# A change to a kernel

A Trainium2 kernel in Tile. Each change is traced through the code before it is run; then its result is given, and at the end why.

## The inputs

From the reference program:

~~~python
D_MODEL = 1024
BATCH = 1
SEQ = 512
DEPTH = 2
HEAD_DIM = 64
A_HEADS = 6
A_PATTERNS = ((128, 1), (512, 4), (2048, 16))
B_HEADS = 5
B_QK_DIM = 32
B_V_DIM = 64
C_HEADS = 5
C_Q_RANK = 192
C_KV_RANK = 128
C_NOPE_DIM = 64
C_ROPE_DIM = 32
C_V_DIM = 64
C_ROPE_THETA = 10000.0
ROPE_THETA = 500000.0
ROPE_FRACTION = 4
IN_COLS = (A_HEADS * HEAD_DIM, A_HEADS * HEAD_DIM, A_HEADS * HEAD_DIM,
           B_HEADS * 2 * B_QK_DIM, B_HEADS * 2 * B_QK_DIM, B_HEADS * B_V_DIM,
           C_Q_RANK, C_KV_RANK, C_ROPE_DIM)
IN_WIDTH = sum(IN_COLS)
MIX_WIDTH = A_HEADS * HEAD_DIM + B_HEADS * B_V_DIM + C_HEADS * C_V_DIM
N_EXPERTS = 16
CAPACITY_FACTOR = 2
EXPERT_FF = 1408
Q_BLOCK = 128
NORM_EPS = 1e-6
SUBLN_EPS = 1e-5
NEG_INF = -1e30
kernel_name = 'hybrid_dilated_diff_mla_ec_encoder'
_drawn_inputs = setup_inputs
def setup_inputs(seed: int = 0) -> dict:
    key = jax.random.key(seed)
    ks = jax.random.split(key, 24)
    f32 = jnp.float32
    def nrm(k, shape, fan_in):
        return jax.random.normal(k, shape, f32) * (fan_in ** -0.5)
    def gain(k, shape):
        return 1.0 + 0.02 * jax.random.normal(k, shape, f32)
    x = jax.random.normal(ks[0], (BATCH, SEQ, D_MODEL), f32)
    offsets = jax.random.randint(ks[1], (BATCH, 1), 0, 1024)
    positions = (jnp.arange(SEQ, dtype=jnp.int32)[None, :] + offsets).astype(jnp.int32)
    return {
        'x': x,
        'positions': positions,
        'attn_norm_g': gain(ks[2], (DEPTH, D_MODEL)),
        'w_in': nrm(ks[3], (DEPTH, D_MODEL, IN_WIDTH), D_MODEL),
        'lam_q1': 0.1 * jax.random.normal(ks[4], (DEPTH, B_QK_DIM), f32),
        'lam_k1': 0.1 * jax.random.normal(ks[5], (DEPTH, B_QK_DIM), f32),
        'lam_q2': 0.1 * jax.random.normal(ks[6], (DEPTH, B_QK_DIM), f32),
        'lam_k2': 0.1 * jax.random.normal(ks[7], (DEPTH, B_QK_DIM), f32),
        'diff_subln_g': gain(ks[8], (DEPTH, B_V_DIM)),
        'mla_q_norm_g': gain(ks[9], (DEPTH, C_Q_RANK)),
        'mla_w_uq': nrm(ks[10], (DEPTH, C_Q_RANK, C_HEADS * (C_NOPE_DIM + C_ROPE_DIM)), C_Q_RANK),
        'mla_kv_norm_g': gain(ks[11], (DEPTH, C_KV_RANK)),
        'mla_w_ukv': nrm(ks[12], (DEPTH, C_KV_RANK, C_HEADS * (C_NOPE_DIM + C_V_DIM)), C_KV_RANK),
        'dil_out_g': gain(ks[13], (DEPTH, A_HEADS * HEAD_DIM)),
        'mla_out_g': gain(ks[14], (DEPTH, C_HEADS * C_V_DIM)),
        'w_out': nrm(ks[15], (DEPTH, MIX_WIDTH, D_MODEL), MIX_WIDTH),
        'ffn_norm_g': gain(ks[16], (DEPTH, D_MODEL)),
        'w_router': nrm(ks[17], (DEPTH, D_MODEL, N_EXPERTS), D_MODEL),
        'w_gate': nrm(ks[18], (DEPTH, N_EXPERTS, D_MODEL, EXPERT_FF), D_MODEL),
        'w_up': nrm(ks[19], (DEPTH, N_EXPERTS, D_MODEL, EXPERT_FF), D_MODEL),
        'w_down': nrm(ks[20], (DEPTH, N_EXPERTS, EXPERT_FF, D_MODEL), EXPERT_FF),
        'final_norm_g': gain(ks[21], (D_MODEL,)),
    }
def setup_inputs(seed=0):
    import zlib
    import numpy as np
    out = dict(_drawn_inputs(seed))
    spreads = {}
    factors = {'lam_q1': 2.934,
     'lam_q2': 7.34,
     'lam_k2': 3.576,
     'diff_subln_g': 4.299,
     'mla_q_norm_g': 4.434,
     'mla_kv_norm_g': 2.698,
     'dil_out_g': 3.372,
     'mla_out_g': 3.927,
     'ffn_norm_g': 3.528,
     'final_norm_g': 2.776}
    for name, (base, spread) in spreads.items():
        noise = np.random.default_rng([zlib.crc32(name.encode()), seed]).standard_normal(out[name].shape)
        drawn = base * np.exp(spread * noise) if base else spread * noise
        out[name] = __import__('jax').numpy.asarray(drawn.astype(out[name].dtype))
    for name, factor in factors.items():
        out[name] = (out[name] * factor).astype(out[name].dtype)
    return out
~~~

## The kernel

This version passes the check below. Parts that the changes do not touch are left out, as marked.

~~~python
import math
from contextlib import ExitStack
import numpy as np
import concourse.bass as bass
import concourse.tile as tile
from concourse import mybir
from concourse.masks import make_identity
from concourse._compat import with_exitstack
F32 = mybir.dt.float32
F32R = mybir.dt.float32r
I32 = mybir.dt.int32
U32 = mybir.dt.uint32
AF = mybir.ActivationFunctionType
ALU = mybir.AluOpType
AX = mybir.AxisListType
PSUM = bass.MemoryType.PSUM
DRAM = bass.MemoryType.DRAM
P = 128
S = 512
D = 1024
L = 2
NT = S // P
KD = D // P
E = 16
FF = 1408
NJ = FF // P
CAP = 64
SLOT = 3072
RING = 3
SEQ = [[0, 1, 2, 3, 4, 7, 8, 9, "s0", 5, 6, *range(10, 16), a, a + 1, "s2", "s1", "hx", *[i for i in range(16, 24) if not a <= i <= a + 1]] for a in (16, 18)]
PAD = 168
AFTER = [[2, 5, 8, 10], [3, 7, 11, 13], [1, 3, 6, 9]]
H_ON = "vvaaaaaa"
L_ON = "ppvvvvvv"
W_AT = [56, 58, 62, 63, 64, 65, 66, 67]
FILL = {65: 3, 66: 3, 67: 6, 68: 6, 69: 6, 70: 3, 71: 3, 72: 3, 73: 3, 74: 3, 75: 3, 76: 3}
LAG = 4
COPY_AT = (1, 3)
KEEP = (12, 13, 14, 15)
A3 = False
WARM_A = (256,)
WARM_AT = 3
WARM_B = (512, 512, 512)
BOTH = "22332222223333" + "33"
def order_out():
    work = []
    for k in range(KD):
        work += [(t, k, "a") for t in range(3)] + [(0, k, "b"), (0, k, "c")]
        if k == KD - 2:
            work += [(1, q, part) for q in range(KD - 1) for part in "bc"]
    work += [(1, KD - 1, "b"), (1, KD - 1, "c")]
    work[-4 if A3 else len(work) : -4 if A3 else len(work)] = [(3, k, "a") for k in (4, 5, 6, 7, 0, 1, 2, 3)]
    ks = {t: [4, 5, 2, 3, 0, 1, 6, 7] for t in (2, 3)}
    for t in map(int, BOTH):
        k = ks[t].pop(0)
        work += [(t, k, "b"), (t, k, "c")]
    return work
XT_ACT = ((3, 1),)
FIRST = 256
PB = 9
RB = 24
SA = 64 ** -0.5
SB = 32 ** -0.5
SC = 96 ** -0.5
BIG = 1.0e30
TWO_PI = 6.283185
INV_A = [1.0, 0.193922758102417, 0.03760603070259094, 0.00729266507551074, 0.001414213445968926,
         0.00027424818836152554, 5.3182957344688475e-05, 1.0313385246263351e-05]
INV_B = [1.0, 0.03760603070259094, 0.001414213445968926, 5.3182957344688475e-05]
INV_C = [1.0, 0.5623413324356079, 0.3162277638912201, 0.17782793939113617, 0.10000000149011612,
# ... lines 71 to 73 left out
SHUF_A = [i ^ 8 if i < 16 else i for i in range(32)]
SHUF_B = [i ^ 4 if i < 8 else i for i in range(32)]
SHUF_C = [i ^ 16 for i in range(32)]
PG_Q, PG_KV, PG_MIX, PG_LAM, PG_WR, PG_FFN, PG_N = 0, 2, 3, 11, 139, 267, 275
CN_INV, CN_MIXS, CN_MIXE, CN_BS, CN_REST, CN_TOK, CN_N = 0, 1, 17, 81, 86, 89, 93
ORDER = [6, 11, 7, 12, 8, 13, 9, 14, 10, 15, 0, 1, 2, 3, 4, 5]
def twelve_bits(v, n):
    out, rest = [], v
    for _ in range(n):
        m, e = math.frexp(rest)
        piece = math.ldexp(math.floor(m * 4096.0), e - 12)
        out.append(piece)
        rest -= piece
    return out
@with_exitstack
def body(ctx, tc, x_in, pos, w_in, w_uq, w_ukv, w_out, w_gate, w_up, w_down, gatt, gfin, params, consts, band, sel, out):
    nc = tc.nc
    cp = ctx.enter_context(tc.tile_pool(name="cp", bufs=1))
    ring = ctx.enter_context(tc.tile_pool(name="ring", bufs=1, reuse_waits="tile"))
    pp = ctx.enter_context(tc.tile_pool(name="pp", bufs=8, space=PSUM))
    dp = ctx.enter_context(tc.tile_pool(name="dp", bufs=1, space=DRAM))
    uid = [0]
    def nm(s):
        uid[0] += 1
        return f"{s}_{uid[0]}"
    def bank():
        return pp.tile([P, 512], F32, tag="ps", name=nm("ps"))
    state = {"extra": None}
    def slot(tag):
        return ring.tile([P, SLOT], F32, tag=tag, name=nm("slot"))
    def load(src):
        v = state["extra"]()
        tc.keep_in_program_order(nc.sync.dma_start(v, src))
        return v
    cn = cp.tile([P, CN_N], F32, name="cn")
    x = cp.tile([P, NT, D], F32, name="x")
    gcol = cp.tile([P, L, KD], F32, name="gcol")
# ... lines 111 to 113 left out
    mhalf = cp.tile([P, 8], F32, name="mhalf")
    nc.vector.memset(mhalf, -0.5)
    ident = cp.tile([P, P], F32, name="ident")
    make_identity(nc, ident)
    ones = cp.tile([P, 1], F32, name="ones")
    nc.vector.memset(ones, 1.0)
    iota = cp.tile([P, P], F32, name="iota")
    tab_d = dp.tile([6, P, S], F32, name="tab_d")
    bst_d = [dp.tile([P, 20, S], F32, name=f"bst_d{l}") for l in range(L)]
    ast_d = [dp.tile([6, P, 3, S], F32, name=f"ast_d{l}") for l in range(L)]
    def power(pool, v, n):
        r = pool.tile([P, 8], F32, tag="rr", bufs=RB, name=nm("r"))[:, :n]
        nc.gpsimd.tensor_tensor(r, v, mhalf[:, :n], op=ALU.pow)
        return r
    def row_rstd(pool, ss, n, eps):
        v = pool.tile([P, 8], F32, tag="rr", bufs=RB, name=nm("v"))[:, :1]
        nc.vector.tensor_scalar(v, ss, 1.0 / n, eps, op0=ALU.mult, op1=ALU.add)
        return power(pool, v, 1)
    def make_angles(pool):
        iota_i = pool.tile([P, S], I32, tag="P", bufs=PB, name="iota_i")[:, :P]
        nc.gpsimd.iota(iota_i, pattern=[[1, P]], base=0, channel_multiplier=0)
        nc.gpsimd.tensor_copy(iota, iota_i)
        sl = pool.tile([P, 6 * P], F32, tag="pt", bufs=4, name="sl")
        nc.sync.dma_start(sl, sel)
        w = [pool.tile([P, S], F32, tag="P", bufs=PB, name=f"tabw{i}").rearrange("p (a b) -> p a b", a=4) for i in range(2)]
        pi, ni = w[0][:, 0].bitcast(I32), w[0][:, 1].bitcast(I32)
        ang, ah, al, f, u, nf = w[0][:, 2], w[0][:, 3], w[1][:, 0], w[1][:, 1], w[1][:, 2], w[1][:, 3]
        for t in range(NT):
            nc.sync.dma_start(pi[32 * t : 32 * t + 32], pos[:, t * P : (t + 1) * P].to_broadcast([32, P]))
        c = twelve_bits(0.5 / math.pi, 3)
        V = nc.vector
        def frac(t):
            yield V.tensor_copy(ni, t)
            yield V.tensor_copy(nf, ni)
            yield V.tensor_sub(t, t, nf)
        def wrap(t):
            yield V.tensor_scalar(nf, t, 0.5, None, op0=ALU.is_gt)
            yield V.tensor_sub(t, t, nf)
            yield V.tensor_scalar(nf, t, -0.5, None, op0=ALU.is_lt)
            yield V.tensor_add(t, t, nf)
        def steps():
            yield tc.keep_in_program_order(V.tensor_copy(ang, pi))
            yield V.tensor_scalar(ang, ang, cn[:, CN_INV : CN_INV + 1], None, op0=ALU.mult)
            yield V.tensor_scalar(ah, ang, 4097.0, None, op0=ALU.mult)
# ... lines 158 to 174 left out
        def sines():
            got = []
            for src, tag in ((f, "w0"), (u, "w1")):
                wide = pool.tile([P, S], F32, tag=tag, name=f"wide_{tag}")
                nc.gpsimd.memset(wide, 0.0)
                for t in range(NT):
                    q = slice(32 * t, 32 * t + 32)
                    nc.scalar.activation(wide[q, t * P : (t + 1) * P], src[q], AF.Sin, scale=TWO_PI)
                got.append(wide)
            return sl, got[0], got[1]
        return steps(), sines
    def make_tables(tabs, sl, cs, sn):
        for i in range(6):
            pt = bank()
            nc.tensor.matmul(pt, sl[:, i * P : (i + 1) * P], cs if i % 2 == 0 else sn, start=True, stop=True)
            q = slice(0, P) if i < 4 else slice(64, 96)
            if i % 2 == 0:
                nc.vector.tensor_scalar(tabs[i][q], pt[q], cn[q, CN_REST + i // 2 : CN_REST + i // 2 + 1], None, op0=ALU.add)
            else:
                nc.vector.tensor_copy(tabs[i][q], pt[q])
            nc.scalar.dma_start(tab_d[i, q], tabs[i][q])
    def attention(l, ap, wk, op):
        lam_init = 0.8 - 0.6 * math.exp(-0.3 * l)
        tab_c = ap.tile([P, 2, S], F32, name="tab_c")
        pg = ap.tile([P, PG_N], F32, name="pg")
        uq0 = ap.tile([P, 480], F32, name="uq0")
        uq1 = tab_c[0:64, 1, :480]
        ukv = ap.tile([P, 5, P], F32, name="ukv")
        cqn2 = ap.tile([P, 2, S], F32, name="cqn")
        krope = ap.tile([P, 2, S], F32R, name="krope")
        vC = ap.tile([P, NT, 320], F32, name="vC")
        vB = ap.tile([P, NT, 320], F32, name="vB")
        lam4 = ap.tile([P, 2], F32, name="lam4")
        ljunk = ap.tile([P, 32], F32, name="ljunk")
        bandt = ap.tile([P, 896], F32, name="bandt")
        vA = ap.tile([P, NT, 384], F32, name="vA")
        for tag, bufs, size in (("P", PB, S), ("st", 4, 4 * S), ("lq", 3, 8), ("lp", 4, 8), ("pad", 1, PAD), ("pt", 4, 4 * S), ("rr", RB, 8), ("w0", 2, S), ("w1", 2, S), ("w2", 2, S), ("w3", 2, S), ("a", 2, E)):
            for _ in range(bufs):
                wk.tile([P, size], F32, tag=tag, bufs=bufs, name=nm("lay"))
        rb = wk.tile([P, S], F32, tag="P", bufs=PB, name="rb")
        xh = op.tile([P, KD, S], F32R, tag="big", name="xh")
        xl = [wk.tile([P, 4, S], F32R, tag="st", bufs=4, name=nm("xl")) for _ in range(2)]
        def pump(n):
            for _ in range(n):
                next(steps, None)
# ... lines 220 to 232 left out
        def fetch():
            if len(loaded) < len(plan):
                c0, n, _ = plan[len(loaded)]
                v = slot(f"s{(len(loaded) + 2) % RING}")[:, : KD * n].rearrange("p (k f) -> p k f", k=KD)
                cuts = (0, 128, n) if not loaded else (0, n)
                for a, b in zip(cuts, cuts[1:]):
                    nc.sync.dma_start(v[:, :, a:b], w_in[l, :, c0 + a : c0 + b].rearrange("(k p) f -> p k f", p=P))
                loaded.append(v)
# ... lines 241 to 251 left out
        def weigh(i):
            if i < len(chunks):
                gi, cols, ks = chunks[i]
                for a, m in cols:
                    v = loaded[gi][:, ks[0] : ks[-1] + 1, a : a + m]
                    g = gcol[:, l, ks[0] : ks[-1] + 1].unsqueeze(2).to_broadcast([P, len(ks), m])
                    tc.keep_in_program_order(nc.gpsimd.tensor_tensor(v, v, g, op=ALU.mult))
        def split(i):
            gi, cols, ks = chunks[i]
            if i > 0 and chunks[i - 1][0] != gi and gi + 2 >= len(loaded):
                fetch()
            n = sum(m for _, m in cols)
            w = wk.tile([P, 2 * KD * P], F32R, tag="pt", bufs=4, name=nm("w"))[:, : 2 * len(ks) * n].rearrange("p (c k f) -> p c k f", c=2, k=len(ks))
# ... lines 265 to 272 left out
        def turn_x(t):
            for h in range(2):
                pt = bank()
                for k in range(4):
                    nc.tensor.transpose(pt[:, k * P : (k + 1) * P], x[:, t, (h * 4 + k) * P : (h * 4 + k + 1) * P], ident)
                pv = pt.rearrange("p (k s) -> p k s", k=4)
                hv = xh[:, h * 4 : h * 4 + 4, t * P : (t + 1) * P]
                nc.scalar.copy(hv, pv)
                nc.vector.tensor_tensor(xl[h][:, :, t * P : (t + 1) * P], pv, hv.bitcast(F32), op=ALU.subtract)
        def row_norms():
            ss = wk.tile([P, 8], F32, tag="rr", bufs=RB, name=nm("ss"))[:, :NT]
            for t in range(NT):
                junk = wk.tile([P, D], F32, tag="pt", bufs=4, name=nm("junk"))
                nc.scalar.activation(junk, x[:, t, :], AF.Square, accum_out=ss[:, t : t + 1])
            v = wk.tile([P, 8], F32, tag="rr", bufs=RB, name=nm("v"))[:, :NT]
            nc.vector.tensor_scalar(v, ss, 1.0 / D, 1e-6, op0=ALU.mult, op1=ALU.add)
            return power(wk, v, NT)
        def spread(r):
            b = bank()
            for t in range(NT):
                nc.tensor.matmul(b[:, t * P : (t + 1) * P], r[:, t : t + 1].to_broadcast([P, P]), ident, start=True, stop=True)
            nc.scalar.copy(rb, b)
# ... lines 295 to 306 left out
        def get_lam():
            for i in range(2):
                a = PG_LAM + 64 * i
                tc.keep_in_program_order(nc.vector.tensor_mul(ljunk, pg[:, a : a + 32], pg[:, a + 32 : a + 64]))
                nc.vector.tensor_reduce(lam4[:, i : i + 1], ljunk, axis=AX.X, op=ALU.add)
            nc.scalar.activation(lam4, lam4, AF.Exp)
            nc.vector.tensor_sub(neglam, lam4[:, 1:2], lam4[:, 0:1])
            nc.vector.tensor_scalar(neglam, neglam, lam_init, None, op0=ALU.subtract)
            tc.keep_in_program_order(nc.vector.tensor_mul(mixg, pg[:, PG_MIX : PG_MIX + 8], cn[:, CN_MIXS + 8 * l : CN_MIXS + 8 * l + 8]))
        def rope(ps, dst, lo, hi, cos, sin, scale, shuf):
            raw = wk.tile([P, S], F32, tag="w0", name=nm("raw"))
            nc.vector.scalar_tensor_tensor(raw[lo:hi], ps, scale, rb[lo:hi], op0=ALU.mult, op1=ALU.mult)
            sw = wk.tile([P, S], F32, tag="w1", name=nm("sw"))
            nc.vector.stream_shuffle(sw[lo:hi], raw[lo:hi], shuf)
            rc = wk.tile([P, S], F32, tag="w2", name=nm("rc"))
            nc.gpsimd.tensor_tensor(rc[lo:hi], raw[lo:hi], cos[lo:hi], op=ALU.mult)
            nc.vector.tensor_tensor(sw[lo:hi], sw[lo:hi], sin[lo:hi], op=ALU.mult)
            nc.vector.tensor_tensor(dst, rc[lo:hi], sw[lo:hi], op=ALU.add)
        cqn = [cqn2[:, 0], tab_c[0:64, 0], cqn2[:, 1]]
        neglam = cp.tile([P, 1], F32, tag="neglam", name=nm("neglam"))
        mixg = cp.tile([P, KD], F32, tag="mixg", name=nm("mixg"))
        sq, cqr = {}, {}
        tabs = []
        def post_c(i, m):
            def go(b):
                n = min(m, 64) if i == 1 else m
                sq[i] = wk.tile([P, S], F32, tag="P", bufs=PB, name=nm("sq"))
                cqr[i] = wk.tile([P, S], F32, tag="P", bufs=PB, name=nm("cqr"))
                nc.vector.tensor_tensor(cqr[i][:n], b[:n], rb[:n], op=ALU.mult)
                nc.scalar.activation(sq[i][:n], cqr[i][:n], AF.Square)
                if i == 1:
                    roped = wk.tile([P, S], F32, tag="w3", name=nm("roped"))[64:96]
                    rope(b[64:96], roped, 64, 96, tabs[4], tabs[5], 1.0, SHUF_C)
                    nc.scalar.copy(krope[64:96, 0], roped)
                    nc.vector.tensor_tensor(krope[64:96, 1], roped, krope[64:96, 0].bitcast(F32), op=ALU.subtract)
            return go
        def c_sums():
            ps = bank()
            for t in range(NT):
                q = slice(t * P, (t + 1) * P)
                nc.tensor.matmul(ps[:, t : t + 1], sq[0][:, q], ones, start=True, stop=False)
                nc.tensor.matmul(ps[:, t : t + 1], sq[1][:64, q], ones[:64], start=False, stop=True)
                nc.tensor.matmul(ps[:, 4 + t : 5 + t], sq[2][:, q], ones, start=True, stop=True)
            v = wk.tile([P, 8], F32, tag="rr", bufs=RB, name=nm("v"))
            nc.vector.tensor_scalar(v[:, 0:4], ps[:, 0:4], 1.0 / 192, 1e-6, op0=ALU.mult, op1=ALU.add)
            nc.vector.tensor_scalar(v[:, 4:8], ps[:, 4:8], 1.0 / 128, 1e-6, op0=ALU.mult, op1=ALU.add)
            sq["r"] = power(wk, v, 8)
        def c_scale():
            for i0, i1, parts in ((0, 4, ((0, P, PG_Q), (1, 64, PG_Q + 1))), (4, 8, ((2, P, PG_KV),))):
                b = bank()
                for t in range(NT):
                    nc.tensor.matmul(b[:, t * P : (t + 1) * P], sq["r"][:, i0 + t : i0 + t + 1].to_broadcast([P, P]), ident, start=True, stop=True)
                for i, n, g in parts:
                    nc.vector.scalar_tensor_tensor(cqn[i][:n], cqr[i][:n], pg[:n, g : g + 1], b[:n], op0=ALU.mult, op1=ALU.mult)
        def c_values():
            for t in range(NT):
                pv = bank()
                nc.tensor.matmul(pv[:, :320].rearrange("p (h c) -> p h c", h=5), cqn[2][:, t * P : (t + 1) * P], ukv[:, :, 64:128], start=True, stop=True)
                nc.scalar.copy(vC[:, t, :], pv[:, :320])
        def halves(roped):
            hi = wk.tile([P, S], F32R, tag="P", bufs=PB, name=nm("hi"))
            lo = wk.tile([P, S], F32R, tag="P", bufs=PB, name=nm("lo"))
            nc.scalar.copy(hi, roped)
            nc.vector.tensor_tensor(lo, roped, hi.bitcast(F32), op=ALU.subtract)
            return hi.bitcast(F32), lo.bitcast(F32)
        def post_b(j):
            def go(b):
                roped = wk.tile([P, S], F32, tag="w3", name=nm("roped"))
                rope(b, roped, 0, P, tabs[2], tabs[3], cn[:, CN_BS + j : CN_BS + j + 1], SHUF_B)
                hi, lo = halves(roped)
                for r0, r1 in ((0, P),) if j != 2 else ((0, 64), (64, P)):
                    m0, m1 = 4 * j + r0 // 32, 4 * j + r1 // 32
                    for c, part in enumerate((hi, lo, hi, lo) if m0 < 10 else (hi, hi, lo, lo)):
                        nc.sync.dma_start(bst_d[l][32 * c : 32 * c + 32, m0:m1, :].rearrange("r m s -> m r s"), part[r0:r1])
            return go
        def post_a(j):
            def go(b):
                roped = wk.tile([P, S], F32, tag="w3", name=nm("roped"))
                rope(b, roped, 0, P, tabs[0], tabs[1], -SA if j < 3 else 1.0, SHUF_A)
                for c, part in enumerate(halves(roped)):
                    for i in range(2) if j > 2 else (c,):
                        h = 2 * (j % 3)
                        nc.sync.dma_start(ast_d[l][h : h + 2, 64 * i : 64 * i + 64, 0 if j < 3 else 1 + c, :], part)
            return go
        events = {}
        def at(step, order, fn):
            events.setdefault(step, []).append((order, len(events.get(step, ())), fn))
        def head_A(h):
            st = []
            def prep(n):
                s = wk.tile([P, 4, S], F32R, tag="st", bufs=4, name=nm("sa"))
                nc.gpsimd.dma_start(s[:, 0:3, :], ast_d[l][h])
                st.append(s)
            def score(ps, t, m):
                for c in range(2):
                    nc.tensor.matmul(ps, st[0][:, 0, t * P : (t + 1) * P], st[0][:, 1 + c, :], start=(c == 0), stop=(c == 1))
            return prep, score, True, 1, vA[:, :, h * 64 : h * 64 + 64]
        def head_B(h):
            st = []
            def prep(n):
                s = wk.tile([P, 4, S], F32R, tag="st", bufs=4, name=nm("st"))
                nc.gpsimd.dma_start(s.rearrange("p (c a) s -> p c (a s)", c=2), bst_d[l].rearrange("p (c a) s -> p c (a s)", c=2)[:, :, 2 * h * S : (2 * h + 2) * S])
                st.append(s)
            def score(ps, t, m):
                nc.tensor.matmul(ps, st[0][:, m, t * P : (t + 1) * P], st[0][:, 2 + m, :], start=True, stop=True)
            return prep, score, False, 2, vB[:, :, h * 64 : h * 64 + 64]
        def head_C(h):
            qk = []
            def prep(n):
                keep = {}
                def stack():
                    qk.append(wk.tile([P, 4, S], F32R, tag="st", bufs=4, name=nm("sc")))
                    nc.gpsimd.dma_start(qk[0][64:96, 2:4], krope[64:96].bitcast(F32))
                def up():
                    bq, bk = bank(), bank()
                    nc.tensor.matmul(bq[0:96], uq0[:, h * 96 : h * 96 + 96], cqn[0], start=True, stop=False)
                    nc.tensor.matmul(bq[0:96], uq1[:, h * 96 : h * 96 + 96], cqn[1], start=False, stop=True)
                    nc.tensor.matmul(bk[0:64], ukv[:, h, 0:64], cqn[2], start=True, stop=True)
                    keep["bq"], keep["k"] = bq, bk
                def out_q():
                    keep["q"] = q = wk.tile([P, S], F32, tag="w2", name=nm("q"))
                    nc.scalar.activation(q[0:96], keep["bq"][0:96], AF.Copy, scale=-SC)
                def hold_k():
                    kr = wk.tile([P, S], F32, tag="w3", name=nm("kr"))
                    nc.scalar.copy(kr[0:64], keep["k"][0:64])
                    keep["k"] = kr
                def out_k():
                    nc.scalar.copy(qk[0][0:64, 2], keep["k"][0:64])
                    nc.vector.tensor_tensor(qk[0][0:64, 3], keep["k"][0:64], qk[0][0:64, 2].bitcast(F32), op=ALU.subtract)
                V = nc.vector if n <= 0 else nc.gpsimd
                def turn_q():
                    keep["sw"] = sw = wk.tile([P, S], F32, tag="w1", name=nm("sw"))
                    nc.vector.stream_shuffle(sw[64:96], keep["q"][64:96], SHUF_C)
                    nc.gpsimd.tensor_tensor(keep["q"][64:96], keep["q"][64:96], tab_c[64:96, 0], op=ALU.mult)
                def mul_q():
                    V.tensor_tensor(keep["sw"][64:96], keep["sw"][64:96], tab_c[64:96, 1], op=ALU.mult)
                def add_q():
                    V.tensor_tensor(keep["q"][64:96], keep["q"][64:96], keep["sw"][64:96], op=ALU.add)
                def split_q():
                    nc.scalar.copy(qk[0][0:96, 0], keep["q"][0:96])
                    V.tensor_tensor(qk[0][0:96, 1], keep["q"][0:96], qk[0][0:96, 0].bitcast(F32), op=ALU.subtract)
# ... lines 448 to 454 left out
            def score(ps, t, m):
                s = qk[0]
                for n, (i, j) in enumerate(((0, 2), (1, 2), (0, 3))):
                    nc.tensor.matmul(ps, s[:96, i, t * P : (t + 1) * P], s[:96, j], start=(n == 0), stop=(n == 2))
# ... lines 459 to 464 left out
        def small():
            return wk.tile([P, 8], F32, tag="rr", bufs=RB, name=nm("sm"))
        def least(ps, mn, t):
            if t is None:
                nc.vector.tensor_reduce(mn, ps, axis=AX.X, op=ALU.min)
            else:
                o0 = 384 - t * P
                nc.vector.tensor_tensor_reduce(out=ps, in0=ps, in1=bandt[:, o0 : o0 + S], scale=1.0, scalar=3.0e38, op0=ALU.add, op1=ALU.min, accum_out=mn)
        def expo(ps, mn, lcol):
            e = wk.tile([P, S], F32, tag="P", bufs=PB, name=nm("P"))
            nc.scalar.activation(e, ps, AF.Exp, bias=mn, scale=-1.0, accum_out=lcol)
            return e
# ... lines 477 to 479 left out
            def scores():
                for m in range(maps):
                    ps.append(bank())
                    score(ps[m], t, m)
            def maxima():
                for m in range(maps):
                    mn.append(small()[:, :1])
                    least(ps[m], mn[m], t if masked else None)
            def exps():
                if maps == 2:
                    ls.append(small()[:, :1])
                for m in range(maps):
                    es.append(expo(ps[m], mn[m], ls[m]))
                keep[n] = es[0]
            def mix():
                nc.vector.reciprocal(ls[1], ls[1])
                nc.vector.scalar_tensor_tensor(ls[1], ls[1], neglam, lcol, op0=ALU.mult, op1=ALU.mult)
                nc.vector.scalar_tensor_tensor(es[0], es[1], ls[1], es[0], op0=ALU.mult, op1=ALU.add)
# ... lines 498 to 510 left out
            def evac():
                bv = b.rearrange("p (k s) -> p k s", k=NT)
                dv = pt[:, :, t * P : (t + 1) * P]
                if True:
                    nc.scalar.copy(dv, bv)
                else:
                    nc.vector.tensor_copy(dv, bv)
            at(n + LAG + 1, 1, evac)
        def values(m, s):
# ... lines 520 to 525 left out
            def copy():
                keep["o"] = oc = wk.tile([P, S], F32, tag="w3", name=nm("oc"))
                nc.scalar.copy(oc, o)
                keep["l"] = l2 = wk.tile([P, 8], F32, tag="lp", bufs=4, name=nm("l2"))
                nc.vector.tensor_mul(l2, lp, lp)
                nc.vector.tensor_mul(l2, l2, cn[:, CN_MIXE + 8 * m : CN_MIXE + 8 * m + 8])
            def back():
                keep["t"] = tk = bank()
                for t in range(NT):
                    nc.tensor.transpose(tk[:, t * P : (t + 1) * P], keep["o"][:, t * P : (t + 1) * P], ident)
            def square():
                keep["q"] = sq_ = wk.tile([P, S], F32, tag="w0", name=nm("sq"))
                nc.scalar.activation(sq_, keep["t"], AF.Square)
            def total():
                ss = wk.tile([P, 8], F32, tag="lp", bufs=4, name=nm("ss"))
                nc.vector.tensor_reduce(ss, keep["q"].rearrange("p (g c) -> p g c", c=64), axis=AX.X, op=ALU.add)
                nc.vector.scalar_tensor_tensor(ss, ss, 1.0 / 64, keep["l"], op0=ALU.mult, op1=ALU.add)
                keep["r"] = r = wk.tile([P, 8], F32, tag="lp", bufs=4, name=nm("r"))
                nc.gpsimd.tensor_tensor(r, ss, mhalf, op=ALU.pow)
            def scale():
                keep["y"] = y = wk.tile([P, S], F32, tag="w0", name=nm("y"))
                nc.vector.tensor_tensor(y.rearrange("p (g c) -> p g c", c=64), keep["t"].rearrange("p (g c) -> p g c", c=64), keep["r"].unsqueeze(2).to_broadcast([P, 8, 64]), op=ALU.mult)
            def forth():
                keep["b"] = b = bank()
                for t in range(NT):
                    nc.tensor.transpose(b[:, t * P : (t + 1) * P], keep["y"][:, t * P : (t + 1) * P], ident)
            def place():
                nc.scalar.activation(oh[:, m, :], keep["b"], AF.Copy, scale=mixg[:, m : m + 1])
                nc.vector.scalar_tensor_tensor(ol[m], keep["b"], mixg[:, m : m + 1], oh[:, m, :].bitcast(F32), op0=ALU.mult, op1=ALU.subtract)
            for d, o_, fn in ((1, 2, copy), (2, 6, back), (3, 2, square), (4, 2, total), (6, 2, scale), (7, 6, forth), (8, 2, place)):
                at(s + d, o_, fn)
# ... lines 557 to 560 left out
        def start(n):
            m, i, t = units[n]
            if m not in pairs:
                pairs[m] = [wk.tile([P, NT, S], F32, tag="pt", bufs=4, name=nm("pt")) for _ in range(2)], wk.tile([P, 8], F32, tag="lq", bufs=3, name=nm("lq"))
            _, score, masked, maps, _ = heads[2 * m + i]
            unit(n, score, masked, pairs[m][1][:, 2 * t + i : 2 * t + i + 1], maps, ent)
        last = len(units)
        def step(n):
            if 0 <= n < last:
                start(n)
            if 0 <= n - LAG < last:
                at(n, 4, lambda n=n: turn(n - LAG))
                if units[n - LAG][1:] == (1, NT - 1):
                    at(n + 2, 6, lambda n=n: values(units[n - LAG][0], n + 2))
            while events.get(n):
                events[n].sort(key=lambda q: q[:2])
                events[n].pop(0)[2]()
            events.pop(n, None)
# ... lines 579 to 581 left out
        held = []
        for i in range(len(chunks)):
# ... lines 584 to 590 left out
            else:
# ... lines 592 to 594 left out
                for kk, k in enumerate(ks):
                    for t in range(NT):
                        q = slice(t * P, (t + 1) * P)
                        for j, (c, xs) in enumerate(((0, xh[:, k, q]), (1, xh[:, k, q]), (0, xl[k // 4][:, k % 4, q]))):
                            nc.tensor.matmul(acc[t][:, :m], xs, w[:, c, kk, :], start=(k == 0 and j == 0), stop=(k == KD - 1 and j == 2))
                    if kk == 0:
                        step(i - feature_major)
            if i + 1 < len(chunks):
                ready = split(i + 1)
            if i == 2:
                tab_ab = wk.tile([P, 4, S], F32, tag="pt", bufs=4, name="tab_ab")
# ... lines 606 to 626 left out
        oh = op.tile([P, KD, S], F32R, tag="big", name="oh")
        raw, wh, wl = {}, {}, {}
        def fetch_out(k0, k1, v, queue=nc.sync):
            for j in range(2):
                h, step_ = ORDER[2 * k0 + j], ORDER[2 * k0 + 2 + j] - ORDER[2 * k0 + j] if k1 > k0 + 1 else 1
                src = w_out[l].rearrange("(h r) d -> r h d", r=64)[:, h : h + (k1 - k0 - 1) * step_ + 1 : step_, :]
                queue.dma_start(v[64 * j : 64 * j + 64], src)
            for k in range(k0, k1):
                raw[k] = v[:, k - k0, :]
# ... lines 636 to 640 left out
        vc = ring.tile([P, 6, S], F32R, tag="s2", name=nm("ol"))
        ol = [vc[:, m, :] for m in range(6)]
        def cut(v):
            return [v[:, h * S : h * S + S] for h in range(2)]
        def split_w(k):
            if k % 2 == 0:
                lo = wk.tile([P, 2, D], F32R, tag="st", bufs=4, name=nm("wl"))
                wl.update({k + i: lo[:, i] for i in range(2)})
            if k < 2:
                wh[k] = [wk.tile([P, S], F32R, tag=f"w{k + 1}", name=nm("wh")) for h in range(2)]
            if k in (2, 4):
                hi = wk.tile([P, 2, D], F32R, tag="pt", bufs=4, name=nm("wh"))
                wh.update({k + i: cut(hi[:, i]) for i in range(2)})
            if k == 6:
                hi = ring.tile([P, 3, D], F32R, tag="s1", name=nm("wh"))
                wh.update({k + i: cut(hi[:, i]) for i in range(2)})
                ol.extend(cut(hi[:, 2]))
            for src, hi, lo in zip(cut(raw[k]), wh[k], cut(wl[k])):
                if H_ON[k] == "a":
                    nc.scalar.copy(hi, src)
                else:
                    nc.vector.tensor_copy(hi, src)
                (nc.gpsimd if L_ON[k] == "p" else nc.vector).tensor_tensor(lo, src, hi.bitcast(F32), op=ALU.subtract)
            if k == 2:
                fetch_out(6, 8, slot("s0")[:, : 2 * D].rearrange("p (k f) -> p k f", k=2), nc.gpsimd)
# ... lines 666 to 668 left out
        def product(t, k, parts="abc"):
            if t not in blocks:
                blocks[t] = [0, bank(), bank()]
            q = slice(t * P, (t + 1) * P)
            hi, lo = oh[:, k, q], ol[k][:, q]
            for part in parts:
                o, w = {"a": (hi, cut(wl[k])), "b": (hi, wh[k]), "c": (lo, wh[k])}[part]
                i = blocks[t][0]
                blocks[t][0] += 1
# ... lines 678 to 681 left out
        def residual(t):
            for h in range(2):
                xv = x[:, t, h * 512 : h * 512 + 512]
                nc.vector.tensor_tensor(xv, blocks[t][1 + h], xv, op=ALU.add)
# ... lines 686 to 694 left out
    for l in range(L):
        with ExitStack() as es:
            ap = es.enter_context(tc.tile_pool(name=f"at{l}", bufs=1, reuse_waits="tile"))
            wk = es.enter_context(tc.tile_pool(name=f"wk{l}", bufs=2, reuse_waits="tile"))
            op = es.enter_context(tc.tile_pool(name=f"op{l}", bufs=1, side="right", reuse_waits="tile"))
            product, work = attention(l, ap, wk, op)
            spots = {}
            def spot(tag, shape, n, name, dtype=F32):
                if tag not in spots or spots[tag][1] + n > spots[tag][2]:
                    size = 2048 if tag == "pt" else S
                    spots[tag] = [wk.tile([P, size], F32, tag=tag, **({"bufs": 4} if tag == "pt" else {}), name=nm(name)), 0, size]
                v, o, _ = spots[tag]
                spots[tag][1] += n
                v = v[: shape[0], o : o + n]
                if dtype != F32:
                    v = v.bitcast(dtype)
                return v if len(shape) == 2 else v.rearrange("p (a b) -> p a b", a=shape[1])
            pg = cp.tile([P, 136], F32, tag="pgf", name=nm("pgf"))
# ... lines 713 to 716 left out
            rows_f = cp.tile([P, 16], F32, tag="rows_f", name=nm("rows_f"))
            rstds = cp.tile([P, NT], F32, tag="rstds", name=nm("rstds"))
            vb = cp.tile([E, CAP], F32, tag="vb", name=nm("vb"))
            ib = cp.tile([E, CAP], F32, tag="ib", name=nm("ib"))
# ... lines 721 to 731 left out
            def rr():
                return wk.tile([P, 8], F32, tag="rr", bufs=RB, name=nm("rr"))[:, :1]
            ss, pl, rs = {}, {}, {}
            def square(t, h):
                if h == 0:
                    ss[t] = wk.tile([P, 8], F32, tag="rr", bufs=RB, name=nm("ss"))[:, :2]
                nc.scalar.activation(junk[h], x[:, t, h * S : (h + 1) * S], AF.Square, accum_out=ss[t][:, h : h + 1])
            def stats(t):
                v, r = rr(), rstds[:, t : t + 1]
                nc.vector.tensor_add(v, ss[t][:, 0:1], ss[t][:, 1:2])
                nc.vector.tensor_scalar(v, v, 1.0 / D, 1e-6, op0=ALU.mult, op1=ALU.add)
                nc.gpsimd.tensor_tensor(r, v, mhalf[:, :1], op=ALU.pow)
                rs[t] = r
            def logits(t, h):
                xT = xTs[turns["xT"] % 3]
                turns["xT"] += 1
                copy = nc.scalar.copy if (t, h) in XT_ACT else nc.vector.tensor_copy
                pt = bank()
                for k in range(4):
                    nc.tensor.transpose(pt[:, k * P : (k + 1) * P], x[:, t, (h * 4 + k) * P : (h * 4 + k + 1) * P], ident)
                copy(xT, pt.rearrange("p (k s) -> p k s", k=4))
                def go():
                    if h == 0:
                        pl[t] = bank()
                    for k in range(4):
                        kk = 4 * h + k
                        nc.tensor.matmul(pl[t][:, :E], xT[:, k, :], wr[:, kk, :], start=(kk == 0), stop=(kk == KD - 1))
                return go
            def choose(t):
# ... lines 761 to 763 left out
                a = wk.tile([P, E], F32, tag="a", bufs=2, name=nm("a"))
# ... lines 765 to 768 left out
                def go():
                    pa = bank()
                    nc.tensor.transpose(pa[:E, :P], a, ident)
                    g, o = (0, t * P) if t * P < FIRST else (1, t * P - FIRST)
                    nc.vector.tensor_copy(aff[g][:, o : o + P], pa[:E, :P])
                return go
            def warm(widths, part=None):
                b = bank()
                if part is not None:
                    nc.tensor.matmul(b[:8, 0:8], part, part, start=True, stop=True)
                for n in widths:
                    nc.tensor.matmul(b[:, :n], x[:, 0, 0:P], x[:, 0, 0:n], start=True, stop=True)
            def best(h):
                for i in range(8):
                    o = (7 - i if h == 0 else i) * 8
                    v8 = vals[h][:, o : o + 8]
                    src, dst = (aff, spare)[i % 2][h], (spare, aff)[i % 2][h]
                    nc.vector.max(v8, src)
                    if i < 7:
                        nc.vector.match_replace(dst, v8, src, -1.0)
                    nc.vector.max_index(idx[h][:, o : o + 8], v8, src)
                    if h == 1 and i == WARM_AT:
                        warm(WARM_B, v8)
            go = {}
            def turn_x(t, h):
                go[t, h] = logits(t, h)
            def add_up(t):
                go.pop((t, 0))()
                go.pop((t, 1))()
                go[t] = choose(t)
            def settle(t):
                go.pop(t)()
                if (t + 1) * P == FIRST:
                    best(0)
                    for j in range(8):
                        nc.gpsimd.tensor_copy(va[:, 7 - j : CAP : 8], vals[0][:, j:CAP:8])
                        nc.gpsimd.tensor_copy(ia[:, 7 - j : CAP : 8], idx[0][:, j:CAP:8])
            def hook(t):
                return [lambda: turn_x(t, 0)], [lambda: turn_x(t, 1), lambda: stats(t)], [lambda: add_up(t)], [lambda: settle(t)]
            def squares(t):
                for h in range(2):
                    square(t, h)
            a0, a1, a2 = hook(0), hook(1), hook(2)
            due = []
            for i, (t, k, part) in enumerate(work):
                while due and due[0][0] <= i:
                    for fn in due.pop(0)[2]:
                        fn()
# ... lines 817 to 825 left out
            for _, _, fns in due:
                for fn in fns:
                    fn()
            warm(WARM_A)
            stats(t)
            add_up(t)
# ... lines 832 to 837 left out
        with tc.tile_pool(name=f"fx{l}", bufs=1, reuse_waits="tile") as fx, tc.tile_pool(name=f"fw{l}", bufs=2, side="right", reuse_waits="tile") as fw:
            hold = {"n": 0, "rest": []}
            def wide():
                return fw.tile([P, 2 * FF], F32, tag="hx", bufs=1, name=nm("hx"))
            def xslot(i):
                return fx.tile([P, FF], F32, tag=f"x{i}", name=nm("xslot"))
            first_x = {i: xslot(i) for i in sorted(q for q in SEQ[l] if isinstance(q, int))}
            def extra():
                if hold["rest"]:
                    return hold["rest"].pop()
                n = hold["n"]
                hold["n"] += 1
                again = [q for q in SEQ[l] if q != "hx" and q not in KEEP]
                which = SEQ[l][n] if n < len(SEQ[l]) else again[(n - len(SEQ[l])) % len(again)]
                if isinstance(which, int):
                    return first_x.pop(which) if which in first_x else xslot(which)
                v = wide() if which == "hx" else slot(which)
                hold["rest"].append(v[:, FF : 2 * FF])
                return v[:, :FF]
            state["extra"] = extra
            def places(p):
                b = bank()
                for i in range(2):
                    nc.tensor.matmul(b[:, 64 * i : 64 * i + 64], ident[0:E, 2 * p + i : 2 * p + i + 1].to_broadcast([E, P]), ib, start=True, stop=True)
                at_ = fw.tile([P, D], F32, tag="xy", bufs=1, name=nm("at"))[:, :S].rearrange("p (t s) -> p t s", t=NT)
                for t in range(NT):
                    nc.vector.tensor_scalar(at_[:, t], b[:, :P], cn[:, CN_TOK + t : CN_TOK + t + 1], rstds[:, t : t + 1], op0=ALU.is_equal, op1=ALU.mult)
                return at_
            before = [x[:, t, :] for t in range(NT)]
            def keep_x():
                for t in range(NT):
                    v = xslot(KEEP[t])[:, :D]
                    nc.scalar.copy(v, x[:, t, :])
                    before[t] = v
            def fill(at_, xe, k0, n):
                b = bank()
                for k in range(n):
                    c = (k0 + k) * P
                    for t in range(NT):
                        nc.tensor.matmul(b[:, k * P : (k + 1) * P], before[t][:, c : c + P], at_[:, t], start=(t == 0), stop=(t == NT - 1))
                nc.vector.tensor_tensor(xe[:, k0 : k0 + n, :], b[:, : n * P].rearrange("p (k s) -> p k s", k=n), gf[:, k0 : k0 + n].unsqueeze(2).to_broadcast([P, n, P]), op=ALU.mult)
            def marks(p):
                oh = fw.tile([P, S], F32R, tag="oh", bufs=1, name=nm("oh"))
                for t in range(NT):
                    nc.vector.tensor_scalar(oh[:, t * P : (t + 1) * P], iota, float(t * P), rows_f[:, p : p + 1], op0=ALU.add, op1=ALU.is_equal)
                return oh
            def gathered():
                return fw.tile([P, KD, P], F32, tag="xe", bufs=1, name=nm("xe"))
            def scatter(oh, y):
                for t in range(NT):
                    for h in range(2):
                        b = bank()
                        nc.tensor.matmul(b, oh[:, t * P : (t + 1) * P].bitcast(F32), y[:, h * 512 : h * 512 + 512], start=True, stop=True)
                        xv = x[:, t, h * 512 : h * 512 + 512]
                        nc.vector.tensor_tensor(xv, b, xv, op=ALU.add)
            cuts = ((0, 46), (46, 46), (92, 36))
            pending = None
            xe, xg = gathered(), places(0)
            fill(xg, xe, 0, 1)
            fill(xg, xe, 1, 1)
            pi = bank()
            for i in range(2):
                q = ident[0:E, i:E:2]
                nc.tensor.matmul(pi[64 * i : 64 * i + 64, 0:8], ib, q, start=True, stop=True)
                nc.tensor.matmul(pi[64 * i : 64 * i + 64, 8:16], vb, q, start=True, stop=True)
            nc.vector.tensor_copy(rows_f, pi[:, 0:16])
            oh = marks(0)
            for p in range(8):
                if 0 < p < 7:
                    xg = places(p + 1)
                acc = []
                for w in (w_gate, w_up):
                    bs = [bank() for _ in cuts]
                    acc.append(bs)
                    for k in range(KD):
                        ws = [load(w[l, 2 * p + i, k * P : (k + 1) * P, :]) for i in range(2)]
                        for b, (q0, qn) in zip(bs, cuts):
                            for i in range(2):
                                nc.tensor.matmul(b[64 * i : 64 * i + 64, : qn * NJ], xe[:, k, 64 * i : 64 * i + 64], ws[i][:, q0 * NJ : (q0 + qn) * NJ], start=(k == 0), stop=(k == KD - 1))
                        if w is w_gate and p == 0 and k % 2 == 0 and k < 6:
                            fill(xg, xe, k + 2, 2)
                        if w is w_gate and p == 0 and k == 5:
                            xg = places(1)
                        if p == 0 and (int(w is w_up), k) == COPY_AT:
                            keep_x()
                        if w is w_gate and k == 3 and pending is not None:
                            scatter(*pending)
                            pending = None
                hx = wide()
                hh, hT = hx[:, :FF].rearrange("p (j q) -> p j q", j=NJ), hx[:, FF:].rearrange("p (j s) -> p j s", j=NJ)
                for g, u, (q0, qn) in zip(acc[0], acc[1], cuts):
                    hv = hh[:, :, q0 : q0 + qn].rearrange("p j q -> p q j")
                    nc.scalar.activation(hv, g[:, : qn * NJ].rearrange("p (q j) -> p q j", j=NJ), AF.Silu)
                    nc.vector.tensor_tensor(hv, u[:, : qn * NJ].rearrange("p (q j) -> p q j", j=NJ), hv, op=ALU.mult)
                if p < 7:
                    nxt = gathered(), marks(p + 1)
                    for h in range(2):
                        fill(xg, nxt[0], 4 * h, 4)
                for j0, n in ((0, 4), (4, 4), (8, 3)):
                    b = bank()
                    for q in range(n):
                        nc.tensor.transpose(b[:, q * P : (q + 1) * P], hh[:, j0 + q, :], ident)
                    nc.vector.tensor_copy(hT[:, j0 : j0 + n, :], b[:, : n * P].rearrange("p (q s) -> p q s", q=n))
                bs = [bank(), bank()]
                for lo in range(0, NJ * D, FF):
                    hi = lo + FF
                    ws = [load(w_down[l, 2 * p + i].rearrange("(p j) d -> p (j d)", j=NJ)[:, lo:hi]) for i in range(2)]
                    e = lo
                    while e < hi:
                        j, h = e // D, e % D // 512
                        z = min(hi, (e // 512 + 1) * 512)
                        for i in range(2):
                            nc.tensor.matmul(bs[h][64 * i : 64 * i + 64, e % 512 : e % 512 + z - e], hT[:, j, 64 * i : 64 * i + 64], ws[i][:, e - lo : z - lo], start=(j == 0), stop=(j == NJ - 1))
                        e = z
                if p < 7:
                    y = fw.tile([P, D], F32, tag="xy", bufs=1, name=nm("y"))
                    for h in range(2):
                        nc.scalar.activation(y[:, h * 512 : h * 512 + 512], bs[h], AF.Copy, scale=rows_f[:, 8 + p : 9 + p])
                    pending = oh, y
                    xe, oh = nxt
            hx = wide()
            yh, yl = hx[:, 0:D].bitcast(F32R), hx[:, D : 2 * D].bitcast(F32R)
            for h in range(2):
                q = slice(h * 512, h * 512 + 512)
                nc.scalar.activation(yh[:, q], bs[h], AF.Copy, scale=rows_f[:, 15:16])
                nc.vector.scalar_tensor_tensor(yl[:, q], bs[h], rows_f[:, 15:16], yh[:, q].bitcast(F32), op0=ALU.mult, op1=ALU.subtract)
            def last_scatter(t):
                for h in range(2):
                    b = bank()
                    for part in (yh, yl):
                        nc.tensor.matmul(b, oh[:, t * P : (t + 1) * P], part[:, h * 512 : h * 512 + 512], start=(part is yh), stop=(part is yl))
                    xv = x[:, t, h * 512 : h * 512 + 512]
                    nc.vector.tensor_tensor(xv, b, xv, op=ALU.add)
# ... lines 971 to 973 left out
            else:
# ... lines 975 to 978 left out
                rs = cp.tile([P, 3, NT], F32, name="rs")
                def scale_out(t):
                    nc.vector.scalar_tensor_tensor(outs[t], x[:, t, :], rs[:, 2, t : t + 1], gt, op0=ALU.mult, op1=ALU.mult)
                    (nc.sync if t % 2 == 0 else nc.scalar).dma_start(out[t * P : (t + 1) * P, :], outs[t])
# ... lines 983 to 991 left out
def shape_constants():
# ... lines 993 to 1013 left out
    for p in range(P):
        for i, (width, rot, off, first) in enumerate(((64, 16, 0, 0), (32, 8, 8, 0), (32, 32, 12, 64))):
            dd = p % width
            if dd < rot and p >= first:
                f = off + dd % (rot // 2)
                sel[f, 2 * i, p] = 1.0
                sel[f, 2 * i + 1, p] = -1.0 if dd < rot // 2 else 1.0
    return consts, band, np.tile(sel.reshape(32, 6 * P), (4, 1))
_INS = ["x", "positions", "w_in", "mla_w_uq", "mla_w_ukv", "w_out", "w_gate", "w_up", "w_down", "gatt", "gfin", "params", "consts", "band", "sel"]
def lay_out(inputs):
    a = {k: np.ascontiguousarray(np.asarray(v)) for k, v in inputs.items()}
    got = {k: a[k] for k in ("w_in", "mla_w_uq", "mla_w_ukv", "w_out", "w_gate", "w_up", "w_down")}
    got["x"] = a["x"].reshape(S, D)
    got["positions"] = a["positions"].reshape(1, S)
# ... lines 1028 to 1044 left out
def kernel(**inputs):
# ... lines 1046 to 1050 left out
    for name in _INS:
        v = np.ascontiguousarray(got[name])
        arrays[f"in_{name}_dram"] = v
        args.append(nc.dram_tensor(f"in_{name}_dram", v.shape, mybir.dt.from_np(v.dtype), kind="ExternalInput").ap())
    args.append(nc.dram_tensor("out_0_dram", (S, D), F32, kind="ExternalOutput").ap())
# ... lines 1056 to 1060 left out
~~~

## The check

Each version is built for the chip and then run in the instruction-level simulator with its race detector on. The run must end, and the outputs must be finite and agree with the reference within bounds. A version can fail by a data race, a semaphore race, a deadlock, NaN or inf, wrong values, a read of memory that it has not written, or a refusal by the build. The simulator fills memory that was never written with NaN and refuses most reads of bytes that still belong to an earlier tile. Tile gives a tile its slot at its first write; tiles of one tag take their slots in the order in which the code first writes them, while other ready work may be reordered; a deadlock over slots is found when the kernel is built. The race detector takes semaphore waits and drains, with what follows from them, as order. Queue order serves between TensorE's matmuls and transposes, except in the row-tile case below; on another engine it does not order a compute instruction's write after an earlier compute instruction's read, whatever the distance. It also counts as data races, when nothing orders them, two engines on one PSUM bank and 32-partition quadrant, reads included; two matmuls from different row tiles of one tiling mode into one bank and quadrant; and two Pool instructions in which different Q7 cores both read or both write the same 16 partitions, the cores being counted from each operand's start partition. A wait on an engine's compute instruction covers its earlier compute instructions. Most reads of SBUF or PSUM bytes last written under another tensor's name are refused, padding included.

## Change 1, to the kernel above

~~~diff
--- before.py
+++ after.py
@@ -35,8 +35,8 @@
 W_AT = [56, 58, 62, 63, 64, 65, 66, 67]
 FILL = {65: 3, 66: 3, 67: 6, 68: 6, 69: 6, 70: 3, 71: 3, 72: 3, 73: 3, 74: 3, 75: 3, 76: 3}
 LAG = 4
-COPY_AT = (1, 3)
-KEEP = (12, 13, 14, 15)
+COPY_AT = (1, 5)
+KEEP = (18, 19, 20, 21)
 A3 = False
 WARM_A = (256,)
 WARM_AT = 3
@@ -941,6 +941,8 @@
                 bs = [bank(), bank()]
                 for lo in range(0, NJ * D, FF):
                     hi = lo + FF
+                    if p == 0 and (2, lo // FF) == COPY_AT:
+                        keep_x()
                     ws = [load(w_down[l, 2 * p + i].rearrange("(p j) d -> p (j d)", j=NJ)[:, lo:hi]) for i in range(2)]
                     e = lo
                     while e < hi:
~~~

### Trace

1. The hunks in order.
 - Constants: `COPY_AT` goes from (1, 3) to (1, 5), and `KEEP` from (12, 13, 14, 15) to (18, 19, 20, 21). They move the call of `keep_x()`, the tags `x18`..`x21` it writes in pool `fx`, and the `again` list, which excludes `KEEP`.
 - Down projection: a test `(2, lo // FF) == COPY_AT` is added before the `w_down` loads, with a possible `keep_x()`. No semaphore, PSUM bank or shape is touched directly.

2. Does the added call ever run? `COPY_AT` is (1, 5), and the new test builds a tuple whose first element is 2, so it is false for every `lo`. The older line `(int(w is w_up), k) == COPY_AT` is true once per layer, at `p == 0`, `w_up`, k=5. So `keep_x()` runs exactly once per layer and `before` is not copied twice. The hunk is inert.

3. Which loads stand before that call? `load` runs twice per k. `w_gate` makes loads 1–16, and `w_up` k=0..5 makes loads 17–28. Each "s0", "s1", "s2" and "hx" entry serves two loads through `hold["rest"]`. Layer 0, a=16:
 - loads 1–8: x0, 1, 2, 3, 4, 7, 8, 9; loads 9–10: s0; loads 11–12: x5, x6;
 - loads 13–18: x10..x15; loads 19–20: x16, x17;
 - loads 21–22: s2; 23–24: s1; 25–26: hx;
 - loads 27–28 (`w_up` k=5): x18, x19; loads 29–30 (k=6): x20, x21; loads 31–32 (k=7): x22, x23.

 In the former version x12..x15 were loaded by load 18, ahead of the call after load 24, so every kept tag had already had its first weight tile. In the new one x20 and x21 have not.

4. Tags x18 and x19 in layer 0: `keep_x` makes a second tile by `xslot(18)`. The pool has `bufs=1`, so `nc.scalar.copy(v, x[:, t, :])` waits for the first tile's readers, the k=5 matmuls. Those precede the call and need nothing from the copy. These two tags close.

5. Tags x20 and x21: who writes first? `first_x` called `xslot(20)` earlier, but a `tile()` call holds no slot; the first write does. The first write under tag `x20` is the copy in `keep_x` for t=2. The second is load 29, which pops `first_x[20]` at `which in first_x` and does `nc.sync.dma_start(v, src)`. With one slot, load 29 must wait until the kept tile is released.

6. When is the kept tile released? `before[2] = v` is read in `fill` by `before[t][:, c : c + P]`, with t over all four tiles. After the call, `fill` runs in `if p < 7:` for p=0 up to p=6. The tile therefore lives until the p=6 fill's matmuls finish.

7. Can those fills run without load 29? Load 29 fills `ws[0]` of `w_up` k=6 at p=0. Its matmuls read `xe[:, 6, ...]` and `ws[i]`. The p=0 fill writes `gathered()`, tag `xe` with `bufs=1`, so its first write waits for the readers of the old `xe`, among them the k=6 matmuls. These wait for load 29, load 29 waits for the kept x20 tile, and that tile waits for the matmuls of all the fills: those of p=0 need no `xe` slot, but those of p=1 to p=6 read `places` tiles of tag `xy`, which come after p=0's `y` and so after load 29. Reordering of ready work cannot break this: the order within a tag is that of the code, and later fills additionally follow later weights. The cycle is closed.

8. Does layer 1 differ? There a=18, so x18 and x19 are loads 19–20 and x16, x17 are loads 27–28. x20 and x21 are still loads 29–30, so the same cycle arises. Layer 0 meets it first.

9. Remaining places. The copy is [128, 1024] F32 into a tile 1408 wide, so it fits. ScalarE reading and writing SBUF is legal; the Trainium skill's SBUF page says all engines but TensorE write SBUF. `x` is still unscattered at p=0, since `pending` is None until the end of that trip. The `again` list loses four entries and regains x12..x15, so its length is unchanged and none of its tags is a kept one. No space grows, since tags `x0`..`x23` already exist.

10. Weighing: the inert hunk, the space, and the x18/x19 copies close. The fault is that `keep_x()` takes the single slots of x20 and x21 before the first weight load into them, while the kept rows are needed to the end of p=6. It holds on every schedule and should surface at the build, before any numeric effect. The forecast is a deadlock over the slots.

Verdict before the run: it deadlocks (chance of passing: 4 in 100).

### Result

The version deadlocked.

~~~text
DeadlockException: Deadlock detected!
Tile pgf_2031_8769 (needed by I-8770, InstDMACopy from kernel.py::713) is waiting for a slot of tag 'pgf' of pool 'cp' (bufs=1); all of that tag's slots are held by pgf_712_2865.
Tile oh_814_3475 (needed by I-3476, InstTensorScalarPtr from kernel.py::882) is waiting for a slot of tag 'oh' of pool 'fw0' (bufs=1); all of that tag's slots are held by oh_792_3278.
Tile xslot_782_3247 (needed by I-3451, InstDMACopy from kernel.py::106) is waiting for a slot of tag 'x20' of pool 'fx0' (bufs=1); all of that tag's slots are held by xslot_810_3447.
Tile xe_813_3474 (needed by I-3497, InstTensorTensor from kernel.py::878) is waiting for a slot of tag 'xe' of pool 'fw0' (bufs=1); all of that tag's slots are held by xe_786_3251.
If the tiles on a line above must be live at the same time, raise bufs= for their tag or give some of them another tag.
  line 1058, in kernel: with tile.TileContext(nc) as tc:
~~~

## Trying a fix

Steps 5 to 8 found this fault. In the `x20` line, xslot_782_3247 is load 29's tile, wanted by I-3451 at line 106, and xslot_810_3447 is the kept copy; xe_813_3474 is step 7's fill. `COPY_AT` must follow loads 29 and 30, thus k=6.

~~~diff
--- before.py
+++ after.py
@@ -36,5 +36,5 @@
 FILL = {65: 3, 66: 3, 67: 6, 68: 6, 69: 6, 70: 3, 71: 3, 72: 3, 73: 3, 74: 3, 75: 3, 76: 3}
 LAG = 4
-COPY_AT = (1, 5)
+COPY_AT = (1, 6)
 KEEP = (18, 19, 20, 21)
 A3 = False
~~~

At `w_up` k=6, loads 29 and 30 have written x20 and x21 in both layers, so each copy waits only for matmuls already issued. `again` excludes all four kept tags, and its other entries keep an even pairing of loads. The fills of p=0 and the first scatter still follow the copy. Space is unchanged. What remains is a left-out line, likely for `outs`, that could depend on the old tags; it weighs little. Chance of passing: 92 in 100.

The patched version passed the check.

The patched version was built and passed the simulator's check in both layers; it was not run on a chip. The patch cures the fault: one constant moves and all four new tags stay. The added `(2, lo // FF) == COPY_AT` test stays inert. k=6 is the earliest value, not the only one. "The fills of p=0" do not all follow the copy: those under `w_gate` precede it. The forecast guessed at left-out lines for `outs`.

## Why change 1 failed

The deciding rule is that a tag with `bufs=1` has one slot, given at the first write in code order. The order comes from the check's text, the single slot from the pool `fx`. In the original kernel `KEEP` named `x12`..`x15`, loaded by load 18, ahead of a copy after load 24.

On a chip. The build stops while the instructions are being ordered, so no program exists and nothing reaches a chip.

The trace in hindsight. The forecast of a deadlock was right. Steps 3, 5, 6 and 7 decided it and hold. Step 8's account of layer 1 was not run in the failing version, as layer 0 (`fx0`) stopped the build; the patched version built both layers. Of the two tags in step 5 the message names `x20` only; `x21` is likely stopped behind load 29, since `load` uses `tc.keep_in_program_order`. The trace did not foresee the `oh` and `pgf` lines, which likely follow from the same stall. It named no second fault, and the run of the patched version showed none.

To carry over. When a copy into a one-slot tag is moved, or its tags are changed, number the loads and check, for every such tag, either that the other tile is written before the copy and its readers need nothing from the copy, or that no use of the copy depends on the tile that is first written after it; an earlier `tile()` call does not hold the slot.
